# A change to a kernel

A Trainium2 kernel in raw Bass for eight cores. Each change is traced through the code before it is run; then its result is given, and at the end why.

## The inputs

From the reference program:

~~~python
D_MODEL = 2048
BATCH = 8
SEQ = 2048
DEPTH = 1
N_META = 16
POOL_WIDTH = D_MODEL // 2
POOL_WINDOWS = (2, 4, 8, 16)
N_POOL_GROUPS = len(POOL_WINDOWS)
POOL_GROUP_DIM = POOL_WIDTH // N_POOL_GROUPS
CONV_WIDTH = D_MODEL // 2
CONV_KERNEL = 31
D_FF = 4 * D_MODEL
IN_COLS = POOL_WIDTH + 2 * CONV_WIDTH + 2 * D_MODEL
RMS_EPS = 1e-6
LN_EPS = 1e-5
def setup_inputs(seed: int = 0) -> dict:
    key = jax.random.key(seed)
    ks = jax.random.split(key, 24)
    f32 = jnp.float32
    n = lambda k, shape, s: jax.random.normal(k, shape, f32) * s
    gain = lambda k, shape: 1.0 + 0.05 * jax.random.normal(k, shape, f32)
    return {
        "x": jax.random.normal(ks[0], (BATCH, SEQ, D_MODEL), f32),
        "meta": n(ks[1], (N_META, D_MODEL), 1.0),
        "g_pre_mix": gain(ks[2], (DEPTH, D_MODEL)),
        "w_in": n(ks[3], (DEPTH, D_MODEL, IN_COLS), D_MODEL ** -0.5),
        "w_pool_grp": n(ks[4], (DEPTH, N_POOL_GROUPS, POOL_GROUP_DIM, POOL_GROUP_DIM), POOL_GROUP_DIM ** -0.5),
        "pool_scale": gain(ks[5], (DEPTH, POOL_WIDTH)),
        "w_pool_out": n(ks[6], (DEPTH, POOL_WIDTH, D_MODEL), POOL_WIDTH ** -0.5),
        "w_dw": n(ks[7], (DEPTH, CONV_KERNEL, CONV_WIDTH), CONV_KERNEL ** -0.5),
        "b_dw": n(ks[8], (DEPTH, CONV_WIDTH), 0.02),
        "conv_ln_g": gain(ks[9], (DEPTH, CONV_WIDTH)),
        "conv_ln_b": n(ks[10], (DEPTH, CONV_WIDTH), 0.02),
        "w_conv_out": n(ks[11], (DEPTH, CONV_WIDTH, D_MODEL), CONV_WIDTH ** -0.5),
        "w_o": n(ks[12], (DEPTH, D_MODEL, D_MODEL), D_MODEL ** -0.5),
        "g_post_mix": gain(ks[13], (DEPTH, D_MODEL)),
        "g_pre_mlp": gain(ks[14], (DEPTH, D_MODEL)),
        "w_up": n(ks[15], (DEPTH, D_MODEL, D_FF), D_MODEL ** -0.5),
        "w_down": n(ks[16], (DEPTH, D_FF, D_MODEL), D_FF ** -0.5),
        "g_post_mlp": gain(ks[17], (DEPTH, D_MODEL)),
    }
~~~

## The kernel

This version passes the check below. Parts that the changes do not touch are left out, as marked.

~~~python
import contextlib
import itertools
import numpy as np
import concourse.bass as bass
import concourse.mybir as mybir
from concourse.bass_utils import run_bass_kernel_spmd
F32 = mybir.dt.float32
BF16 = mybir.dt.bfloat16
F16 = mybir.dt.float16
AF = mybir.ActivationFunctionType
ALU = mybir.AluOpType
AX = mybir.AxisListType
# ... lines 13 to 17 left out
TP = 1024
NPASS = SEQ // TP
# ... lines 20 to 37 left out
    def at(self, sem, *step):
        if self.strict:
            return self.value[(sem,) + step]
        return self.value.get((sem,) + step, 1)
# ... lines 42 to 44 left out
    def wait_ge(self, sem, n):
        return self
# ... lines 47 to 50 left out
def build_program():
# ... lines 52 to 63 left out
    w_dn_d = din("w_dn", [32, 128, 4096])
# ... lines 65 to 72 left out
        return nc.alloc_sbuf_tensor_at(f"{name}_{cnt[0]}", list(shape), dt, offset=off).ap()
    ptr = [SB_BASE]
    def room(nbytes):
        at = ptr[0]
        ptr[0] += (nbytes + 31) // 32 * 32
        return at
    cst = sb(room(344 * 4), [128, 344], F32, "cst")
    wdw = cst[:, 0:248]
    gpm, gpl, gqm, gql = (cst[:, 248 + 16 * i:264 + 16 * i] for i in range(4))
    psc, bdw, lng, lnb = (cst[:, 312 + 8 * i:320 + 8 * i] for i in range(4))
    ones_f = sb(room(512), [128, 128], F32, "ones")
    eps = sb(room(12), [128, 3], F32, "eps")
    halo_z = sb(room(480), [128, 8, 15], F32, "haloz")
    halo_a = sb(room(480), [128, 8, 30], BF16, "haloa")
    wgrp = sb(room(4096), [128, 4, 2, 256], BF16, "wgrp")
    R0 = room(4 * 8192)
    U0 = room(32768)
    F0 = room(65536)
    H0 = room(32768)
    A0 = room(8 * 1056 * 2)
    P0 = room(16384)
    S0 = room(22528)
    SLOT_AT = [R0 + 8192 * i for i in range(4)] + [A0, A0 + 8192, P0, P0 + 8192]
    slots = [sb(SLOT_AT[i], [128, 4096], BF16, f"slot{i}") for i in range(8)]
    slots_up = [sb(SLOT_AT[i], [128, 16, 256], F16, f"slotup{i}") for i in range(4)]
    U = sb(U0, [128, 2, 16, 512], BF16, "u")
    raw = sb(A0, [128, 16, 512], BF16, "raw")
    un = sb(U0, [128, 2, 16, 512], F16, "un")
    sm1, sm2, sm4 = (sb(A0 + 8192 * i, [128, 8, 512], F16, f"sm{i}") for i in range(3))
    wsum = [sb(at, [128, 3, 8, 128], F16, "wsum") for at in (A0 + 24576, S0 + 4096)]
    F = sb(F0, [128, 2, 16, 512], F32, "f")
    zx = [sb(F0 + 4160 * i, [128, 1040], F32, f"zx{i}") for i in range(4)]
    gsa = [sb(F0 + 32768 * h, [128, 16, 512], BF16, f"gsa{h}") for h in range(2)]
    gsb = [sb(F0 + 32768 * h + 16384, [128, 16, 512], BF16, f"gsb{h}") for h in range(2)]
    hid = sb(H0, [128, 16, TP], BF16, "hid")
    cc = sb(H0, [128, 8, TP], F32, "cc")
    pB = [[sb(H0 + 4096 * j + 2048 * h, [128, 512], BF16, f"pB{j}_{h}") for j in range(8)] for h in range(2)]
    hsq = sb(H0, [128, 8, 512], F32, "hsq")
    vst = sb(H0 + 16384, [128, 2, TP], F32, "vst")
    sgst = sb(H0 + 24576, [128, 2, TP], F32, "sgst")
    aa = sb(A0, [128, 8, 1056], BF16, "aa")
    pA = sb(P0, [128, 8, TP], BF16, "pA")
    def piece(i, name):
        return sb(S0 + 2048 * i, [128, 512], F32, name)
    acs, acq = piece(0, "acs"), piece(1, "acq")
    csq = [piece(2 + i, f"csq{i}") for i in range(2)]
    sa = [[sb(U0 + 16384 * (1 - h) + 2048 * i, [128, 512], F32, f"sa{h}{i}") for i in range(8)] for h in range(2)]
    idle = piece(4, "idle")
    tb = [piece(6 + i, f"tb{i}") for i in range(2)]
    pt = [sb(S0 + 8192 + 4160 * i, [128, 1040], F32, f"pt{i}") for i in range(2)]
    accY, accH, r_o = piece(8, "accY"), piece(9, "accH"), piece(10, "ro")
    e4 = [piece(i, f"e4{i}") for i in range(2)]
    r_h = [piece(i, f"rh{i}") for i in range(2)]
    snap = [piece(i, f"snap{i}") for i in (5, 6, 7)] + [sb(A0 + 30720, [128, 512], F32, "snapx")] + [
        piece(i, f"snap{i}") for i in (0, 1)]
    hqs = [piece(2 + i, f"hqs{i}") for i in range(3)]
    NRS = 3
    rs = [piece(5 + i, f"rs{i}") for i in range(NRS)]
    x_r = [accY, accH]
    n_r = [r_o, piece(9, "rn1")]
    i_r = [r_o, piece(7, "ri1")]
    xsq0 = [accY, accH]
    metaT = sb(S0 + 2048, [128, 16, 16], F32, "metaT")
    msq = sb(S0 + 3072, [128, 16, 16], F32, "msq")
    vm = sb(S0, [128, 8, 16], F32, "vm")
    sgm = sb(S0 + 512, [128, 8, 16], F32, "sgm")
    uTm = sb(S0 + 1024, [128, 16, 16], BF16, "uTm")
    mss = sb(S0 + 1536, [128, 16], F32, "mss")
    mrt = sb(S0 + 1600, [128, 16], F32, "mrt")
    rowA = [cc[:, i, 0:512] for i in range(8)]
    rowB = [sb(H0 + 16384 + 2048 * i, [128, 512], F32, f"rowB{i}") for i in range(8)]
    rowX = [piece(2 + i, f"rowX{i}") for i in range(3)]
    rowV = [piece(2 + i, f"rowV{i}") for i in range(6)]
    rowU = sb(U0, [128, 16, 512], F32, "rowU")
    banks = [nc.alloc_psum_tensor(f"pb{i}", [128, 512], F32).ap() for i in range(8)]
    GATES = [(kind, t) for t in range(8) for kind in ("ga", "gb") if (kind, t) not in (("gb", 1), ("gb", 2))]
    FRONT = [("v", 0), ("g", 0), ("z", 0), ("z", 1), ("gb", 1), ("gb", 2), ("v", 1), ("g", 1), ("z", 2), ("z", 3), ("v", 2),
             ("g", 2), ("v", 3), ("g", 3)] + GATES
    FULL, LATE = (0, 1, 2, 3, 4, 5), (6, 7)
    IN_AT = {"z": 0, "v": 4, "g": 8, "ga": 12, "gb": 20}
# ... lines 153 to 159 stand in the diff
    def add_tile(name, src, slot):
        i = len(tiles)
        tile_to.append(slots_up[slot].rearrange("p k c -> p (k c)") if name[0] == "up" and name[2] > 0 else slots[slot])
        tile_no[name] = i
        tiles.append(src)
        slot_of.append(slot)
        slot_before.append(users[slot][-1] if users[slot] else None)
        users[slot].append(i)
        slot_use.append(len(users[slot]))
    after_conv, after_pool, after_sums = {}, {}, {}
    HALVED = [w_po_d[i] for i in range(4)] + [w_co_d[i] for i in range(4)] + [w_o_d[i] for i in range(8)]
    for s in range(NPASS):
        ahead = [((kind, s, t), w_in_d[IN_AT[kind] + t]) for kind, t in FRONT]
        for h in range(2):
            for og in range(4):
                ahead += [(("po", s, h, og), w_half_d[og]), (("co", s, h, og), w_half_d[4 + og])]
            if h == 0:
                ahead += [(("wo", s, 0, t), w_half_d[8 + t]) for t in range(8)]
        ring = itertools.cycle(range(4))
        for i, (name, src) in enumerate(ahead):
            add_tile(name, src, i + 2 if s == 0 and i in (4, 5) else next(ring))
# ... lines 181 to 192 stand in the diff
        for t in (6, 7):
            after_pool[tile_no["wo", s, 1, t]] = s
    def cols(s, h):
        return slice(s * TP + h * 512, s * TP + h * 512 + 512)
    def groups(s):
        if s + 1 < NPASS:
            return [(0, 0, 512), (1, 0, 512)]
        return [(0, 0, 512), (1, 0, 256), (1, 256, 256)]
    LAST = NPASS - 1
    T = Counts()
    BK = {}
    with contextlib.ExitStack() as es:
        def semaphore(name):
            return es.enter_context(nc.semaphore("s_" + name))
        mm_done, act_done, dve_done = semaphore("mm_done"), semaphore("act_done"), semaphore("dve_done")
        tile_in = [semaphore(f"tile{i}") for i in range(8)]
        x0_in = [semaphore(f"x0_{i}") for i in range(8)]
        x1_in = [semaphore(f"x1_{i}") for i in range(4)]
        rowA_in = [semaphore(f"rowA{i}") for i in range(8)]
        rowB_in = [semaphore(f"rowB{i}") for i in range(8)]
        rowX_in = [semaphore(f"rowX{i}") for i in range(3)]
        rowV_in = [semaphore(f"rowV{i}") for i in range(6)]
        rowU_in = [semaphore(f"rowU{i}") for i in range(4)]
        h_kept = [semaphore(f"h_kept{i}") for i in range(2)]
        out_kept = [semaphore(f"out_kept{i}") for i in range(2)]
        halved = semaphore("halved")
        cst_in, meta_in, wgrp_in = (semaphore(n) for n in ("cst_in", "meta_in", "wgrp_in"))
        block = es.enter_context(nc.Block())
        def bank_of(*step):
            return banks[BK.get(step, 0)]
        def rowX_no(s, h, k):
            return (s - 1) * 32 + h * 16 + k
        def rowV_no(kind, s, h, k):
            return ((s - 1) * 64 if kind == "U" else s * 64 + 32) + h * 16 + k
        def tensor(e):
            ring = [0]
            freed = [None] * 8
            def take(i, step, by):
                if freed[i] is not None:
                    who, st = freed[i]
                    e.wait_ge(act_done if who == "act" else dve_done, T.at(who, *st))
                freed[i] = (by, step)
                BK[step] = i
                return banks[i]
            def next_bank(step, by):
                i = ring[0] % 6
                ring[0] += 1
                return take(i, step, by)
            def arrive(name):
                i = tile_no[name]
                e.wait_ge(tile_in[slot_of[i]], 16 * slot_use[i])
                return slots[slot_of[i]]
            def leave(name):
                T.value[("mm", "tile", tile_no[name])] = T.now["mm"]
            def group(step, by, w, n, c0, nk, rhs, pace=None, cols_n=512):
                bk = next_bank(step, by)
                for k in range(nk):
                    if pace is not None:
                        pace(k)
                    inst = e.matmul(bk[:, 0:cols_n], lhsT=w[:, k * n + c0:k * n + c0 + 128], rhs=rhs(k), start=(k == 0),
                                    stop=(k == nk - 1))
                inst.then_inc(mm_done, T.up("mm", *step))
            def raw_tile(kind, h, w):
                steps = [(kind, 0, oc, h) for oc in range(2)]
                bks = [next_bank(step, "act" if h == 1 and kind != "z" else "dve") for step in steps]
                for k in range(16):
                    if kind == "v" and h == 1:
                        e.wait_ge(dve_done, T.at("dve", "ux", h, k))
                    elif kind == "v":
                        e.wait_ge(act_done, T.at("act", "ux", h, k))
                    for oc in range(2):
                        inst = e.matmul(bks[oc], lhsT=w[:, k * 256 + oc * 128:k * 256 + oc * 128 + 128], rhs=raw[:, k, :],
                                        start=(k == 0), stop=(k == 15))
                        if k == 15:
                            inst.then_inc(mm_done, T.up("mm", *steps[oc]))
            def meta_group(kind, j, w, c0, i):
                step = ("m" + kind, j)
                bk = take(6 + i, step, "act")
                for k in range(16):
                    inst = e.matmul(bk[:, 0:16], lhsT=w[:, k * 256 + c0:k * 256 + c0 + 128], rhs=uTm[:, k, :],
                                    start=(k == 0), stop=(k == 15))
                inst.then_inc(mm_done, T.up("mm", *step))
            def ones_sum(step, acc, by, bk=6, n=512, c0=0):
                b = take(bk, step, by)
                e.matmul(b[:, c0:c0 + n], lhsT=ones_f, rhs=acc, start=True, stop=True).then_inc(
                    mm_done, T.up("mm", *step))
# ... lines 279 to 284 left out
            def in_tile(kind, s, t, w, halves):
                for h in halves:
                    for oc in range(2):
                        group((kind, s, 2 * t + oc, h), "act", w, 256, oc * 128, 16, lambda k: U[:, h, k, :], u_pace(s, h))
            def in_tile_pairs(kind, s, t, w, n_gate):
                for oc in range(2):
                    for h in range(2):
                        group((kind, s, 2 * t + oc, h), "act", w, 256, oc * 128, 16, lambda k: U[:, h, k, :], u_pace(s, h))
# ... lines 293 to 298 left out
            for s in range(NPASS):
# ... lines 300 to 327 left out
                def group_maps():
                    if s == 0:
                        e.wait_ge(wgrp_in, 16)
                    for g in range(4):
                        e.wait_ge(dve_done, T.at("dve", "dsb", s, 2 * g + 1))
                        for h in range(2):
                            for dj in range(2):
# ... lines 335 to 339 left out
                                inst.then_inc(mm_done, T.up("mm", "grp", s, 2 * g + dj, h))
# ... lines 341 to 372 left out
                def out_tile(h, t):
                    w = arrive(("wo", s, h, t))
                    for oc in range(2):
# ... lines 376 to 378 left out
                        group(("y", s, h, 2 * t + oc), "dve", w, 256, oc * 128, 16, lambda k: U[:, h, k, :], pace)
                    leave(("wo", s, h, t))
                def branches(h):
                    for pr in range(8 + AHEAD):
# ... lines 383 to 387 left out
                        if pr >= AHEAD - 1 and pr - AHEAD + 1 < 8:
                            convolved(h, pr - AHEAD + 1)
# ... lines 390 to 397 left out
                def up_tile(q, t, halves):
                    w = arrive(("up", s, q, t))
                    for oc in range(2):
                        for h in halves:
# ... lines 402 to 404 left out
                            group(("up", s, q, 2 * t + oc, h), "act", w, 256, oc * 128, 16, lambda k: U[:, h, k, :], pace)
# ... lines 406 to 410 left out
                def dn_first(q, steps, w):
                    at = [next_bank(step, "dve") for step, oc, h in steps]
                    for k0, k1 in ((0, 14), (14, 16)):
                        for bk, (step, oc, h) in zip(at, steps):
                            for k in range(k0, k1):
                                e.wait_ge(act_done, T.at("act", "hid", s, q, k, h))
                                inst = e.matmul(bk, lhsT=w[:, k * 256 + oc * 128:k * 256 + oc * 128 + 128],
                                                rhs=hid[:, k, h * 512:(h + 1) * 512], start=(k == 0), stop=(k == 15))
                            if k1 == 16:
                                inst.then_inc(mm_done, T.up("mm", *step))
                def dn_tile(q, t):
                    w = arrive(("dn", s, q, t))
                    if t == 0 and q > 0:
                        dn_first(q, [(("dn", s, q, oc, h), oc, h) for oc in range(2) for h in range(2)], w)
                    else:
                        for oc in range(2):
                            for h in range(2):
                                pace = None
                                if t == 0 and oc == 0:
                                    pace = lambda k: e.wait_ge(dve_done, T.at("dve", "hid", s, q, k, h))
                                group(("dn", s, q, 2 * t + oc, h), "dve", w, 256, oc * 128, 16,
                                      lambda k: hid[:, k, h * 512:(h + 1) * 512], pace)
# ... lines 433 to 436 left out
                    leave(("dn", s, q, t))
                def product(step, by, rhs, w):
# ... lines 439 to 441 left out
                    inst.then_inc(mm_done, T.up("mm", *step))
                def seven(q):
                    for t in range(8):
# ... lines 445 to 456 left out
                        product(("p5", s, q, t), "dve", lambda k: sm1[:, k, :], lambda k: ws[:, 0, k, :])
                        product(("p3", s, q, t), "dve", lambda k: sm4[:, k, :], lambda k: w[:, 8 + k, 128:256])
# ... lines 459 to 475 left out
                for g, (h, c0, n) in enumerate(groups(s)):
                    for t in range(8):
                        w = arrive(("dn", s, 3, t))
                        if t == 0 and g == 0:
                            dn_first(3, [(("dn3", s, g, oc), oc, 0) for oc in range(2)], w)
                        else:
                            for oc in range(2):
                                pace = None
                                if t == 0 and oc == 0 and c0 == 0:
                                    pace = lambda k: e.wait_ge(act_done, T.at("act", "hid", s, 3, k, h))
                                group(("dn3", s, g, 2 * t + oc), "dve", w, 256, oc * 128, 16,
                                      lambda k: hid[:, k, h * 512 + c0:h * 512 + c0 + n], pace, n)
                        leave(("dn", s, 3, t))
# ... lines 489 to 492 left out
            last = len(groups(LAST)) - 1
            h, c0, n = groups(LAST)[last]
            e.wait_ge(dve_done, T.at("dve", "af", LAST, last, 15))
            ones_sum(("NF", LAST, last), (accY, accH)[h][:, c0:c0 + n], "act", 6, n)
        def scalar(e):
            def root(step, dst, n=512, bias=eps[:, 0:1]):
                e.wait_ge(mm_done, T.at("mm", *step))
# ... lines 500 to 525 left out
            def in_evict(kind, s, j, h):
                e.wait_ge(mm_done, T.at("mm", kind, s, j, h))
# ... lines 528 to 558 left out
            def meta_evict(kind, j):
                e.wait_ge(mm_done, T.at("mm", "m" + kind, j))
# ... lines 561 to 589 left out
            for s in range(NPASS):
# ... lines 591 to 595 left out
                def group_evict():
                    for g in range(4):
                        for h in range(2):
                            e.wait_ge(mm_done, T.at("mm", "grp", s, 2 * g + 1, h))
# ... lines 600 to 604 left out
                def raw_copy(kind, held):
                    for j in range(2):
                        e.wait_ge(mm_done, T.at("mm", kind, 0, j, 1))
# ... lines 608 to 676 left out
                def y_evict(h, oc):
                    e.wait_ge(mm_done, T.at("mm", "y", s, h, oc))
# ... lines 679 to 683 left out
                def mlp_in(h, k):
# ... lines 685 to 687 left out
                    e.activation(out=U[:, h, k, :], in_=F[:, h, k, :], func=AF.Copy, scale=gpl[:, k:k + 1]).then_inc(
                        act_done, T.up("act", "u2", s, h, k))
                def h_square(h, k, n):
                    if k == 0:
                        if h == 0:
                            e.wait_ge(mm_done, T.at("mm", "NO", s, 1))
# ... lines 694 to 697 left out
                def relu(q, jj, h, n):
                    e.wait_ge(mm_done, T.at("mm", "up", s, q, jj, h))
# ... lines 700 to 743 left out
                e.wait_ge(dve_done, T.at("dve", "dn", s, 0, 15, 1))
                def relu_square(q, t, oc, h, n):
# ... lines 746 to 750 left out
                    e.activation(out=hid[:, j, h * 512:(h + 1) * 512], in_=snap[n % 6], func=AF.Square).then_inc(
                        act_done, T.up("act", "hid", s, q, j, h))
                    T.value[("act", "snap", s, n)] = T.now["act"]
                for q in range(1, 4):
                    for t in range(8):
                        n = ((q - 1) * 8 + t) * 4
                        e.wait_ge(mm_done, T.at("mm", "p1", s, q, t))
# ... lines 758 to 777 left out
                for g, (h, c0, w) in enumerate(groups(s)):
                    for oc in range(16):
# ... lines 780 to 783 left out
                        if s == LAST:
# ... lines 785 to 789 left out
            last = len(groups(LAST)) - 1
            h, c0, w = groups(LAST)[last]
            root(("NF", LAST, last), e4[h][:, c0:c0 + w], w)
        def vector(e):
# ... lines 794 to 804 left out
            def raw_u(k):
                e.wait_ge(x1_in[k // 4], 16)
                if k == 0:
                    e.wait_ge(mm_done, T.at("mm", "v", 0, 1, 0))
# ... lines 809 to 816 left out
            def scaled(h, k):
                e.scalar_tensor_tensor(out=U[:, h, k, :], in0=F[:, h, k, :], scalar=gpm[:, k:k + 1], in1=i_r[h],
                                       op0=ALU.mult, op1=ALU.mult).then_inc(dve_done, T.up("dve", "u", 0, h, k))
            def raw_evict(kind, h):
                half = slice(h * 512, (h + 1) * 512)
                for j in range(2):
                    e.wait_ge(mm_done, T.at("mm", kind, 0, j, h))
# ... lines 824 to 867 left out
            def tail(s, h, k):
# ... lines 869 to 871 left out
                if k > 0:
                    n = rowV_no("H", s, h, k - 1)
                    e.wait_ge(rowV_in[n % 6], 16 * (n // 6 + 1))
                    e.wait_ge(dve_done, T.at("dve", "fr", s, h, k - 1))
                    add(F[:, h, k - 1, :], F[:, h, k - 1, :], rowV[n % 6], "fin", s, h, k - 1)
            def last_tail(g, i):
                h, c0, w = groups(LAST)[g]
                part = F[:, h, 4 * i:4 * i + 4, c0:c0 + w]
                e.wait_ge(act_done, T.at("act", "fg", LAST, g, 4 * i + 3))
                e.tensor_tensor(out=part, in0=part, in1=e4[h][:, c0:c0 + w].unsqueeze(1).broadcast_to([128, 4, w]),
                                op=ALU.mult).then_inc(dve_done, T.up("dve", "fr", LAST, g, i))
                if c0 == 0:
                    e.wait_ge(rowU_in[i], 16 * (h + 1))
                e.wait_ge(dve_done, T.at("dve", "fr", LAST, g, i))
                add(part, part, rowU[:, 4 * i:4 * i + 4, c0:c0 + w], "fin", LAST, g, i)
            for s in range(NPASS):
# ... lines 888 to 891 left out
                def glu(j):
# ... lines 893 to 897 left out
                    if s == 0 and j == 0:
                        e.wait_ge(mm_done, T.at("mm", "z", 0, 1, 1))
# ... lines 900 to 935 left out
                def pool(j):
                    z = zx[j % 4]
                    if s == 0 and j == 0:
                        e.wait_ge(mm_done, T.at("mm", "tile", tile_no["gb", 0, 2]))
# ... lines 940 to 968 left out
                def ln_stats(h):
                    e.wait_ge(mm_done, T.at("mm", "lnq", s, h))
# ... lines 971 to 987 left out
                def gate_a(h, pr):
                    ring = sa[h]
                    for j in (2 * pr, 2 * pr + 1):
                        e.wait_ge(mm_done, T.at("mm", "ya", s, h, j))
# ... lines 992 to 995 left out
                def gate_b(h, pr):
                    ring = sa[h]
                    for j in (2 * pr, 2 * pr + 1):
                        e.wait_ge(mm_done, T.at("mm", "yb", s, h, j))
# ... lines 1000 to 1003 left out
                    for j in (2 * pr, 2 * pr + 1):
                        e.wait_ge(dve_done, T.at("dve", "yb", s, h, j))
                        add(U[:, h, j, :], tb[j % 2], ring[j % len(ring)], "m", s, h, j)
# ... lines 1007 to 1031 left out
                def square_hid(q, jj, h, n):
                    e.wait_ge(act_done, T.at("act", "up", s, q, jj, h))
                    e.tensor_tensor(out=hid[:, jj, h * 512:(h + 1) * 512], in0=rs[n % NRS], in1=rs[n % NRS],
                                    op=ALU.mult).then_inc(dve_done, T.up("dve", "hid", s, q, jj, h))
# ... lines 1036 to 1079 left out
                for pr in range(AHEAD):
                    gate_a(0, pr)
                for pr in range(8):
                    gate_b(0, pr)
                    if pr + AHEAD < 8:
                        gate_a(0, pr + AHEAD)
# ... lines 1086 to 1107 left out
                for pr in range(AHEAD):
                    gate_a(1, pr)
                inverse(r_o, "NO", s, 0)
                for pr in range(8):
                    gate_b(1, pr)
                    if pr + AHEAD < 8:
                        gate_a(1, pr + AHEAD)
# ... lines 1115 to 1144 left out
                def unit(h, k):
                    if h == 0 and k == 0:
                        e.wait_ge(mm_done, T.at("mm", "up", s, 0, 15, 1))
# ... lines 1148 to 1161 left out
                def w_sum(q, t, i):
                    w, to = slots_up[t % 4], wsum[t % 2]
                    b11, b12, b21, b22 = w[:, 0:8, 0:128], w[:, 0:8, 128:256], w[:, 8:16, 0:128], w[:, 8:16, 128:256]
                    if i == 0:
                        n = tile_no["up", s, q, t]
                        e.wait_ge(tile_in[slot_of[n]], 16 * slot_use[n])
                        if t >= 2:
                            e.wait_ge(mm_done, T.at("mm", "p4", s, q, t - 2))
                        elif q > 1:
                            e.wait_ge(mm_done, T.at("mm", "p4", s, q - 1, t + 6))
# ... lines 1172 to 1176 left out
                def plus(to, a, read, q, t, *step):
                    e.wait_ge(mm_done, T.at("mm", read, s, q, t))
                    add(to, bank_of(read, s, q, t), a, *step)
                def combine(q, t, ahead):
# ... lines 1181 to 1198 left out
                    plus(low, low, "p5", q, t, "low", s, q, t)
                    if n >= 4:
                        e.wait_ge(act_done, T.at("act", "snap", s, n - 3))
                    plus(c22, high, "p5", q, t, "up", s, q, 2 * t + 1, 1)
                    T.value[("dve", "p5", s, q, t)] = T.now.get("dve", 1)
                    if ahead:
                        w_sum(q, t + 1, 3)
                    e.wait_ge(dve_done, T.at("dve", "low", s, q, t))
                    plus(low, low, "p3", q, t, "up", s, q, 2 * t + 1, 0)
                    T.value[("dve", "p3", s, q, t)] = T.now.get("dve", 1)
                    e.wait_ge(dve_done, T.at("dve", "up", s, q, 2 * t + 1, 1))
                    plus(high, high, "p4", q, t, "up", s, q, 2 * t, 1)
                    T.value[("dve", "p4", s, q, t)] = T.now.get("dve", 1)
                for oc in range(16):
                    for k in (2 * oc, 2 * oc + 1):
                        if k < 16:
                            unit(0, k)
                            unit(1, k)
                    for h in range(2):
                        if oc == 0:
                            e.wait_ge(h_kept[h], 16 * (s + 1))
                            e.wait_ge(dve_done, T.at("dve", "r2", s, h))
                        e.wait_ge(mm_done, T.at("mm", "dn", s, 0, oc, h))
                        e.wait_ge(dve_done, T.at("dve", "un", s, h, oc))
                        e.tensor_tensor(out=F[:, h, oc, :], in0=bank_of("dn", s, 0, oc, h), in1=r_2[h],
                                        op=ALU.mult).then_inc(dve_done, T.up("dve", "dn", s, 0, oc, h))
                    if oc == 13:
                        for i in range(4):
                            w_sum(1, 0, i)
                    if oc >= 8:
                        tok_sums(oc - 8)
                for q in range(1, 4):
                    for t in range(8):
                        if q == 1 and t == 0:
                            e.wait_ge(dve_done, T.at("dve", "sm4", s, 7))
                        combine(q, t, t < 7)
                        if q == 2 and t == 1 and s + 1 < NPASS:
                            inverse(n_r[0], "N1", s + 1, 0)
                            inverse(n_r[1], "N1", s + 1, 1)
                    if q < 3:
                        for oc in range(16):
                            if oc == 14:
                                for i in range(4):
                                    w_sum(q + 1, 0, i)
                            for h in range(2):
                                e.wait_ge(mm_done, T.at("mm", "dn", s, q, oc, h))
                                add(F[:, h, oc, :], bank_of("dn", s, q, oc, h), F[:, h, oc, :], "dn", s, q, oc, h)
                                if q == 1 and s + 1 < NPASS:
                                    i = oc * 2 + h
                                    hh, k = i // 16, i % 16
                                    acc = x_r[hh]
                                    e.wait_ge(act_done, T.at("act", "q1", s + 1, hh, k))
                                    if k == 0:
                                        e.tensor_copy(out=acc, in_=banks[7]).then_inc(
                                            dve_done, T.up("dve", "a1", s + 1, hh, 0))
                                    else:
                                        add(acc, banks[7], acc, "a1", s + 1, hh, k)
                def f_sum(g, oc):
                    h, c0, w = groups(s)[g]
                    acc = (accY, accH)[h][:, c0:c0 + w]
                    e.wait_ge(act_done, T.at("act", "fq", s, g, oc))
                    if oc > 0:
                        e.wait_ge(dve_done, T.at("dve", "af", s, g, oc - 1))
                    if oc == 0:
                        e.tensor_copy(out=acc, in_=bank_of("dn3", s, g, oc)[:, 0:w]).then_inc(
                            dve_done, T.up("dve", "af", s, g, oc))
                    else:
                        add(acc, bank_of("dn3", s, g, oc)[:, 0:w], acc, "af", s, g, oc)
                    T.value[("dve", "dn3", s, g, oc)] = T.now.get("dve", 1)
                def next_u(i):
                    h, k = i // 16, i % 16
                    r = rowV_no("U", s + 1, h, k)
                    e.wait_ge(rowV_in[r % 6], 16 * (r // 6 + 1))
                    e.scalar_tensor_tensor(out=U[:, h, k, :], in0=rowV[r % 6], scalar=gpm[:, k:k + 1],
                                           in1=n_r[h], op0=ALU.mult, op1=ALU.mult).then_inc(
                        dve_done, T.up("dve", "u", s + 1, h, k))
                for g, (h, c0, w) in enumerate(groups(s)):
                    for oc in range(17):
                        if oc < 16:
                            part = F[:, h, oc, c0:c0 + w]
                            e.wait_ge(mm_done, T.at("mm", "dn3", s, g, oc))
# ... lines 1280 to 1288 stand in the diff
                        if g > 0 and s < LAST and oc >= 3:
                            tail(s, 0, oc - 3)
                        if g > 0 and s == LAST and oc in (4, 7, 10, 13):
                            last_tail(g - 1, (oc - 4) // 3)
                if s < LAST:
                    for k in range(14, 17):
                        tail(s, 0, k)
            last = len(groups(LAST)) - 1
            h, c0, w = groups(LAST)[last]
            inverse(e4[h][:, c0:c0 + w], "NF", LAST, last)
            for i in range(4):
                last_tail(last, i)
        def gpsimd(e):
            for i, src in enumerate(tiles):
                if i == 0:
                    e.wait_ge(x0_in[4], 16)
                if i == 5:
                    e.dma_start(out=wgrp.rearrange("p a b c -> p (a b c)"), in_=w_grp_d).then_inc(wgrp_in, 16)
                if i == tile_no["po", 0, 0, 0]:
                    e.wait_ge(halved, 16 * len(HALVED))
                if slot_before[i] is not None:
                    e.wait_ge(mm_done, T.at("mm", "tile", slot_before[i]))
                if i in after_conv:
                    for j in (4, 5, 6, 7):
                        e.wait_ge(dve_done, T.at("dve", "tap", after_conv[i], j, 1, KCONV - 1))
# ... lines 1314 to 1320 stand in the diff
        def sync(e):
            e.dma_start(out=cst, in_=cst_d).then_inc(cst_in, 16)
            for g in range(8):
                e.dma_start(out=F[:, 0, 2 * g:2 * g + 2, :],
                            in_=x_d[2 * g:2 * g + 2].rearrange("k p t -> p k t")[:, :, cols(0, 0)]).then_inc(x0_in[g], 16)
            e.dma_start(out=metaT.rearrange("p k t -> p (k t)"), in_=meta_d).then_inc(meta_in, 16)
            e.wait_ge(tile_in[6], 16)
            for g in range(4):
                e.dma_start(out=F[:, 1, 4 * g:4 * g + 4, :],
                            in_=x_d[4 * g:4 * g + 4].rearrange("k p t -> p k t")[:, :, cols(0, 1)]).then_inc(x1_in[g], 16)
            def keep_out(s, h, g):
                e.wait_ge(dve_done, T.at("dve", "fin", s, h, 4 * g + 3))
                e.dma_start(out=out_d[4 * g:4 * g + 4].rearrange("k p t -> p k t")[:, :, cols(s, h)],
                            in_=F[:, h, 4 * g:4 * g + 4, :]).then_inc(out_kept[h], 16)
            def row_x(s, h, k):
                n = rowX_no(s, h, k)
                if n >= 3:
                    e.wait_ge(act_done, T.at("act", "q1", s, (n - 3) % 32 // 16, (n - 3) % 16))
                e.dma_start(out=rowX[n % 3], in_=x_d[k][:, cols(s, h)]).then_inc(rowX_in[n % 3], 16)
            def row_v(kind, s, h, k):
                n = rowV_no(kind, s, h, k)
                if n >= 6:
                    p, at = (n - 6) // 64, (n - 6) % 64
                    if at < 32:
                        e.wait_ge(dve_done, T.at("dve", "u", p + 1, at // 16, at % 16))
                    else:
                        e.wait_ge(dve_done, T.at("dve", "fin", p, at % 32 // 16, at % 16))
                src = x_d if kind == "U" else h_d
                e.dma_start(out=rowV[n % 6], in_=src[k][:, cols(s, h)]).then_inc(rowV_in[n % 6], 16)
            for s in range(NPASS):
                e.wait_ge(mm_done, T.at("mm", "yb", s, 0, 15))
                for k in range(16):
                    if k >= 8:
                        e.wait_ge(dve_done, T.at("dve", "h", s, 0, k - 8))
                    e.dma_start(out=rowA[k % 8], in_=x_d[k][:, cols(s, 0)]).then_inc(rowA_in[k % 8], 16)
                e.wait_ge(mm_done, T.at("mm", "yb", s, 1, 15))
                for k in range(16):
                    if k < 8:
                        e.wait_ge(dve_done, T.at("dve", "h", s, 0, 12 + k // 2))
                    else:
                        e.wait_ge(dve_done, T.at("dve", "h", s, 1, k - 8))
                    e.dma_start(out=rowB[k % 8], in_=x_d[k][:, cols(s, 1)]).then_inc(rowB_in[k % 8], 16)
                e.dma_start(out=h_d.rearrange("k p t -> p k t")[:, :, cols(s, 0)], in_=F[:, 0, :, :]).then_inc(
                    h_kept[0], 16)
                e.wait_ge(dve_done, T.at("dve", "h", s, 1, 15))
                e.dma_start(out=h_d.rearrange("k p t -> p k t")[:, :, cols(s, 1)], in_=F[:, 1, :, :]).then_inc(
                    h_kept[1], 16)
                if s < LAST:
                    e.wait_ge(mm_done, T.at("mm", "p4", s, 1, 7))
                    for h in range(2):
                        for k in range(16):
                            row_x(s + 1, h, k)
                    e.wait_ge(act_done, T.at("act", "hid", s, 3, 14, 1))
                    for h in range(2):
                        for k in range(16):
                            row_v("U", s + 1, h, k)
                    for h in range(2):
                        for k in range(16):
                            row_v("H", s, h, k)
                            if k % 4 == 3 and k > 3:
                                keep_out(s, h, k // 4 - 1)
                        keep_out(s, h, 3)
            e.wait_ge(mm_done, T.at("mm", "p4", LAST, 3, 7))
            def last_rows(h, i):
                e.dma_start(out=rowU[:, 4 * i:4 * i + 4, :],
                            in_=h_d[4 * i:4 * i + 4].rearrange("k p t -> p k t")[:, :, cols(LAST, h)]).then_inc(
                    rowU_in[i], 16)
            for i in range(4):
                last_rows(0, i)
            for g, (h, c0, w) in enumerate(groups(LAST)):
                for i in range(4):
                    e.wait_ge(dve_done, T.at("dve", "fin", LAST, g, i))
                    at = LAST * TP + h * 512 + c0
                    e.dma_start(out=out_d[4 * i:4 * i + 4].rearrange("k p t -> p k t")[:, :, at:at + w],
                                in_=F[:, h, 4 * i:4 * i + 4, c0:c0 + w]).then_inc(out_kept[h], 16)
                    if h == 0:
                        last_rows(1, i)
            e.wait_ge(out_kept[0], 64 * NPASS)
            e.wait_ge(out_kept[1], 64 * NPASS + 64)
        for _ in range(2):
# ... lines 1401 to 1448 left out
~~~

## The check

Each version is built for the chip and then run in the instruction-level simulator with its race detector on. The run must end, and the outputs must be finite and agree with the reference within bounds. A version can fail by a data race, a semaphore race, a deadlock, NaN or inf, wrong values, a read of memory that it has not written, or a refusal by the build. The simulator fills memory that was never written with NaN and refuses most reads of bytes that still belong to an earlier tile.

## Change 1, to the kernel above

~~~diff
--- before.py
+++ after.py
@@ -153,7 +153,7 @@
     RAW, NEXT = FRONT[:3], FRONT[3:6]
     SUMS_AT, ROOT_AT = (15, 2), (15, 3)
     SQUARES_AT = {(3, 3): (0, 1), (8, 3): (2, 3), (12, 0): (4, 5), (15, 0): (6, 7)}
-    AHEAD = 3
+    AHEAD, LAG = 3, 4
     tiles, tile_no, slot_of, slot_use, slot_before = [], {}, [], [], []
     users = [[] for _ in range(8)]
     tile_to = []
@@ -181,12 +181,17 @@
         for t in range(8):
             add_tile(("wo", s, 1, t), w_half_d[8 + t], t)
         for q in range(4):
+            if q == 3:
+                for t in (4, 5):
+                    add_tile(("dn", s, 3, t), w_dn_d[24 + t], t + 2)
             for t in range(8):
                 add_tile(("up", s, q, t), w_up_d[q * 8 + t], t if q == 0 else t % 4)
             for t in range(8):
-                add_tile(("dn", s, q, t), w_dn_d[q * 8 + t], t if q == 3 else t % 4)
+                if q < 3 or t < 4:
+                    add_tile(("dn", s, q, t), w_dn_d[q * 8 + t], t % 4)
             if q == 3:
-                for t in range(4, 8):
+                for t in (6, 7):
+                    add_tile(("dn", s, 3, t), w_dn_d[24 + t], t - 2)
                     after_sums[tile_no["dn", s, 3, t]] = s
         for t in (4, 5):
             after_conv[tile_no["wo", s, 1, t]] = s
@@ -1280,9 +1285,10 @@
                             add(part, bank_of("dn3", s, g, oc)[:, 0:w], part, "dn3", s, g, oc, "sum")
                         if oc > 0:
                             f_sum(g, oc - 1)
-                        if g == 0 and s < LAST and oc < 16:
-                            next_u(2 * oc)
-                            next_u(2 * oc + 1)
+                        if s < LAST and (oc >= LAG if g == 0 else oc < LAG - 1):
+                            i = oc - LAG + 17 * g
+                            next_u(2 * i)
+                            next_u(2 * i + 1)
                         if g > 0 and oc == 2:
                             h0, d0, w0 = groups(s)[g - 1]
                             inverse(e4[h0][:, d0:d0 + w0], "NF", s, g - 1)
@@ -1314,7 +1320,7 @@
                 if i in after_pool:
                     e.wait_ge(mm_done, T.at("mm", "ya", after_pool[i], 1, 15))
                 if i in after_sums:
-                    e.wait_ge(act_done, T.at("act", "hid", after_sums[i], 3, 14, 1))
+                    e.wait_ge(mm_done, T.at("mm", "p5", after_sums[i], 3, 7))
                 e.dma_start(out=tile_to[i], in_=src).then_inc(tile_in[slot_of[i]], 16)
                 if 8 <= i < 8 + len(HALVED):
                     e.dma_start(out=w_half_d[i - 8], in_=HALVED[i - 8]).then_inc(halved, 16)
~~~

### Trace

1. The diff, in order.
 - `LAG = 4` joins `AHEAD = 3`.
 - Tile list: for q = 3, `("dn", s, 3, 4)` and `5` are queued before the eight `up` tiles, in slots 6 and 7. `dn` 0..3 stay in slots 0..3. `dn` 6 and 7 come last, in slots 4 and 5, and only these two enter `after_sums`.
 - `next_u` moves from group 0, oc 0..15, to group 0, oc 4..16, plus group 1, oc 0..2. It reads `rowV`, `gpm` and `n_r[h]`, and writes `U`.
 - The `after_sums` wait changes from `act` `hid` 3, 14, 1 to `mm` `p5` 3, 7.

2. Slot bookkeeping. The last phase needs eight resident tiles: 0..3 in slots 0..3, 4 and 5 in 6 and 7, and 6 and 7 in 4 and 5. All slots are distinct, so two groups can reread them. The source is `w_dn_d[24 + t]`, rows 28..31 for t = 4..7, the same rows as before. `arrive` looks slots up by name, with `slot_use` counted in list order. Slot 6 holds `up` 0,6 and then `dn` 3,4, and slot 4 holds `up` 0,4 and then `dn` 3,6. The counts agree.

3. Bytes. `A0 = room(16896)`, and 16896 is 528 times 32, so P0 = A0 + 16896. P0 takes 16384, so S0 = A0 + 33280. As offsets from A0:
 - slot 4: 0..8192; slot 5: 8192..16384
 - slot 6: 16896..25088; slot 7: 25088..33280
 - `sm1`: 0..8192; `sm2`: 8192..16384; `sm4`: 16384..24576
 - `wsum[0]`: 6144 bytes, 24576..30720
 - `snapx` (`snap[3]`): 30720..32768
 
 Slot 6 covers `sm4` from 16896 to its end and 512 bytes of `wsum[0]`. Slot 7 covers the rest of `wsum[0]` and all of `snapx`.

4. Can the early load of `dn` 3,4 land while `sm4` is still wanted? The queue in `gpsimd` issues it after `dn` 2,7. That one waits for the last user of slot 3, `("mm", "tile", dn 2,3)`. Then `dn` 3,4 itself waits only for `slot_before`, which is `up` 0,6, finished long before. It is not in `after_sums`, and nothing printed puts it in `after_conv` or `after_pool`, whose visible entries are `wo` tiles. So the DMA goes out around the time TensorE is on `dn` 2,4.

5. Who reads `sm4` later? `seven(q)` has `product(("p3", s, q, t), "dve", lambda k: sm4[:, k, :], ...)`. Vector's loop `for q in range(1, 4)` with `combine(q, t, ...)` shows q = 3 still runs all of t = 0..7, each waiting on `p3` of q = 3. At t = 0, k = 0, `sm4[:, 0, :]` sits at 16384..17408, and slot 6 overlaps it from 16896. At k = 7 it is 23552..24576, wholly inside slot 6. `sm4` is built once per pass: `tok_sums(oc - 8)` runs during q = 0 only. It is not rewritten for q = 3.

6. Is there an order between that DMA and the q = 3 `p3` matmuls? The DMA increments `tile_in[6]`. TensorE waits on `tile_in[6]` only in `arrive(("dn", s, 3, 4))`, in the final groups after all sums. The `up` 3,t tiles signal `tile_in[0..3]`. They are issued later on the same queue. In the other direction, the DMA's waits reach only `dn` 2,3, before q = 3. Nothing holds the write back until after those matmuls, and if the write lands first, `p3` multiplies weights instead of token sums. It is likely a race.

7. Slot 7 has the same kind of overlap. `w_sum(3, 0, i)` at oc = 14 of q = 2 writes `wsum[0]`, and even t of q = 3 writes it again; neither waits on `tile_in[7]`. ScalarE's `relu_square` reads `snap[n % 6]`, which for n % 6 == 3 is `snapx` inside slot 7. These writes would also damage the resident `dn` 3,5 tile.

8. The changed wait for `dn` 3,6 and 3,7: slots 4 and 5 hold `sm1` and `sm2`, ending at 16384 exactly where `sm4` begins. The printed `p5` reads `sm1`, and the following `p3` reads `sm4`, outside these slots. Skill text states that matmuls start and complete in program order, so `p5` at 3,7 closes the `sm1` reads up to there. The reads of `sm2` and the products after `p3` are in lines left out. No deadlock: `up` 3,7 and `dn` 3,0..3 are queued before this wait, and `p5` 3,7 needs none of the tiles behind it.

9. `next_u` indices. Group 0: oc = 4 gives i = 0, oc = 10 gives i = 6, oc = 16 gives i = 12. Group 1: i = oc - 4 + 17, so oc = 0, 1, 2 give 13, 14, 15. All 32 slices are covered once, in order. `tail` starts at group 1, oc = 3, after the last `next_u`, so the `rowV` ring still drains U rows before H rows and cannot stick here.

10. Does `n_r` survive until the later calls? `n_r = [r_o, piece(9, "rn1")]`, and `accH = piece(9, "accH")`: the same bytes, S0 + 18432. In group 1, h = 1, so `f_sum` uses `accH`. At oc = 1, `f_sum(1, 0)` does `tensor_copy(out=acc, ...)` over piece 9. Afterwards `next_u(28)` and `next_u(29)`, with h = 1 and k = 12, 13, read `n_r[1]`; oc = 2 does the same for k = 14, 15. The old placement finished inside group 0, where `f_sum` touches only `accY` (piece 8). U for the next pass would be scaled by partial sums of squares. Further, `next_u` waits only on `rowV_in` between that Vector write and read, and the skill's Vector page says DRAIN does not make a same-engine read-after-write safe, so this pair is unordered.

11. Weighing. Build legality is not in doubt: no operand changes shape, dtype or engine. The overwritten `n_r[1]` gives wrong values in pass 1's input, but it sits later in the run and is itself an unguarded write then read. The load of `dn` 3,4 and 3,5 over `sm4`, `wsum[0]` and `snapx` comes first, in pass 0 before q = 3. The race detector is expected to report it before outputs are compared.

Verdict before the run: it fails with a data race (chance of passing: 2 in 100).

### Result

The version read memory that it had not written, or went out of bounds.

~~~text
RuntimeError: Attempt to read data for sbuf tensor sm2_24_66 (id: 29) accessed memory that's potentially conflicting with
  - slot6_13_55 (line 73, 
~~~

## Why change 1 failed

Another version passed the same check. Against the failing version:

~~~diff
--- before.py
+++ after.py
@@ -181,18 +181,13 @@
         for t in range(8):
             add_tile(("wo", s, 1, t), w_half_d[8 + t], t)
         for q in range(4):
-            if q == 3:
-                for t in (4, 5):
-                    add_tile(("dn", s, 3, t), w_dn_d[24 + t], t + 2)
             for t in range(8):
                 add_tile(("up", s, q, t), w_up_d[q * 8 + t], t if q == 0 else t % 4)
             for t in range(8):
-                if q < 3 or t < 4:
-                    add_tile(("dn", s, q, t), w_dn_d[q * 8 + t], t % 4)
+                add_tile(("dn", s, q, t), w_dn_d[q * 8 + t], t if q == 3 else t % 4)
             if q == 3:
-                for t in (6, 7):
-                    add_tile(("dn", s, 3, t), w_dn_d[24 + t], t - 2)
-                    after_sums[tile_no["dn", s, 3, t]] = s
+                for t in range(4, 8):
+                    after_sums[tile_no["dn", s, 3, t]] = s, t
         for t in (4, 5):
             after_conv[tile_no["wo", s, 1, t]] = s
         for t in (6, 7):
@@ -1285,10 +1280,9 @@
                             add(part, bank_of("dn3", s, g, oc)[:, 0:w], part, "dn3", s, g, oc, "sum")
                         if oc > 0:
                             f_sum(g, oc - 1)
-                        if s < LAST and (oc >= LAG if g == 0 else oc < LAG - 1):
-                            i = oc - LAG + 17 * g
-                            next_u(2 * i)
-                            next_u(2 * i + 1)
+                        if g == 0 and s < LAST and oc >= LAG:
+                            for i in range(3 * (oc - LAG), min(32, 3 * (oc - LAG) + 3)):
+                                next_u(i)
                         if g > 0 and oc == 2:
                             h0, d0, w0 = groups(s)[g - 1]
                             inverse(e4[h0][:, d0:d0 + w0], "NF", s, g - 1)
@@ -1320,7 +1314,13 @@
                 if i in after_pool:
                     e.wait_ge(mm_done, T.at("mm", "ya", after_pool[i], 1, 15))
                 if i in after_sums:
-                    e.wait_ge(mm_done, T.at("mm", "p5", after_sums[i], 3, 7))
+                    s, t = after_sums[i]
+                    e.wait_ge(mm_done, T.at("mm", "p3" if t == 6 else "p5", s, 3, 7))
+                    if t == 7:
+                        e.wait_ge(act_done, T.at("act", "hid", s, 3, 14, 0))
+                    if t == 5 and s < LAST:
+                        for r in range(rowV_no("U", s + 1, 0, 0), rowV_no("U", s + 1, 0, 6)):
+                            e.wait_ge(rowV_in[r % 6], 16 * (r // 6 + 1))
                 e.dma_start(out=tile_to[i], in_=src).then_inc(tile_in[slot_of[i]], 16)
                 if 8 <= i < 8 + len(HALVED):
                     e.dma_start(out=w_half_d[i - 8], in_=HALVED[i - 8]).then_inc(halved, 16)
~~~

The deciding rule is the check's: a read of bytes that now belong to another tensor is refused. The message names `sm2`, but `sm1, sm2, sm4 = (sb(A0 + 8192 * i, ..., f"sm{i}") ...)` gives the variable `sm4` that name, at A0+16384 to A0+24576. `slots[6]` starts at `P0`, A0+16896, so 7680 bytes per partition overlap.

Change 1 queues `("dn", s, 3, 4)` for slot 6 ahead of the q = 3 `up` tiles, outside `after_sums`. Its DMA goes out once `dn` 2,3 is used, while `dn` 2,4 to 2,7 remain: 4 × 64 = 256 matmuls, about 55 µs at the skill's warm spacing of 215.7 ns. The tile is 1 MiB, about 6 µs of transfer on the DMA page. It lands, and a later read of `sm4` is refused, likely by the q = 3 `p3` product, since the message does not name the reader.

Hunk 1 of the repair puts `dn` 3,4 and 3,5 back behind the `up` tiles, gives slots 6 and 7 to `dn` 3,6 and 3,7, and enters all four in `after_sums`. Hunk 3 makes t == 6, the slot over `sm4`, wait for `"p3"` at 3,7. This cures the fault by ordering the load after those reads. A chip would be harmed too: nothing holds the DMA back, and `p3` would multiply weight bytes. Not run.

The trace in hindsight. The place was found in steps 3 to 6; the failure class was not. Step 6 says "if the write lands first, `p3` multiplies weights" and goes on only to call it a race. Step 11 then expects "The race detector", without checking which check meets the overlap first. The printed lines show that the load is issued before the `up` tiles of q = 3 on the same queue, and the check refuses a read of another tensor's bytes. The steps also missed that variable `sm4` is built under the name `sm2`.

Step 10's overwrite of `n_r[1]` is real in the code. Not run. The passing version lacks that fault, since its `n_r[1]` reads all end in group 0, before `f_sum` writes `accH`.

To carry over. When a change loads a tile earlier into memory that is shared by address, list every tensor overlapping the slot in bytes and find the wait behind its last read. If the load is ordered after the earlier reads and before such a read, expect the stale-tile refusal rather than a race report.
